# A change to a kernel

A Trainium2 kernel in raw Bass for eight cores. Each change is traced through the code before it is run; then its result is given, and at the end why.

## The inputs

From the reference program:

~~~python
D_MODEL = 1024
BATCH = 4
SEQ = 4096
DEPTH = 1
CHUNK = 64
Q_BLOCK = 128
N_HEADS = 8
HEAD_DIM = 64
V_DIM = 2 * HEAD_DIM
QK_WIDTH = N_HEADS * 2 * HEAD_DIM
ATTN_WIDTH = N_HEADS * V_DIM
CONV_CH = D_MODEL
CONV_WIDTH = 31
D_FF = 4 * D_MODEL
ROPE_THETA = 10000.0
LN_EPS = 1e-5
DEEPNORM_ALPHA = (2.0 * DEPTH) ** 0.25
DEEPNORM_BETA = (8.0 * DEPTH) ** -0.25
SPLIT_SIZES = (QK_WIDTH, QK_WIDTH, ATTN_WIDTH, 2 * CONV_CH, 2 * D_MODEL)
SPLIT_POINTS = tuple(int(v) for v in np.cumsum(SPLIT_SIZES)[:-1])
def setup_inputs(seed: int = 0) -> dict:
    key = jax.random.key(seed)
    ks = jax.random.split(key, 32)
    L, D = DEPTH, D_MODEL
    f32 = jnp.float32
    def nrm(k, shape, scale):
        return jax.random.normal(k, shape, f32) * scale
    x = jax.random.normal(ks[0], (BATCH, SEQ, D), f32)
    offset = jax.random.randint(ks[1], (BATCH, 1), 0, 1024, dtype=jnp.int32)
    positions = (offset + jnp.arange(SEQ, dtype=jnp.int32)[None, :]).astype(jnp.int32)
    s_in = D ** -0.5
    w_q = nrm(ks[2], (L, D, QK_WIDTH), s_in)
    w_k = nrm(ks[3], (L, D, QK_WIDTH), s_in)
    w_v = nrm(ks[4], (L, D, ATTN_WIDTH), s_in * DEEPNORM_BETA)
    w_glu = nrm(ks[5], (L, D, 2 * CONV_CH), s_in)
    w_gate = nrm(ks[6], (L, D, 2 * D), s_in)
    w_in = jnp.concatenate([w_q, w_k, w_v, w_glu, w_gate], axis=-1)
    return {
        "x": x,
        "positions": positions,
        "w_in": w_in,
        "b_glu": nrm(ks[7], (L, 2 * CONV_CH), 0.02),
        "b_gate": nrm(ks[8], (L, 2 * D), 0.02),
        "lambda_q1": nrm(ks[9], (L, HEAD_DIM), 0.1),
        "lambda_k1": nrm(ks[10], (L, HEAD_DIM), 0.1),
        "lambda_q2": nrm(ks[11], (L, HEAD_DIM), 0.1),
        "lambda_k2": nrm(ks[12], (L, HEAD_DIM), 0.1),
        "subln_g": 1.0 + nrm(ks[13], (L, V_DIM), 0.02),
        "dw_kernel": nrm(ks[14], (L, CONV_WIDTH, CONV_CH), CONV_WIDTH ** -0.5),
        "dw_bias": nrm(ks[15], (L, CONV_CH), 0.02),
        "conv_ln_g": 1.0 + nrm(ks[16], (L, CONV_CH), 0.02),
        "conv_ln_b": nrm(ks[17], (L, CONV_CH), 0.02),
        "w_pw2": nrm(ks[18], (L, CONV_CH, D), CONV_CH ** -0.5 * DEEPNORM_BETA),
        "b_pw2": nrm(ks[19], (L, D), 0.02),
        "w_out": nrm(ks[20], (L, D, D), D ** -0.5 * DEEPNORM_BETA),
        "ln1_g": 1.0 + nrm(ks[21], (L, D), 0.02),
        "ln1_b": nrm(ks[22], (L, D), 0.02),
        "w_ff1": nrm(ks[23], (L, D, D_FF), D ** -0.5),
        "w_ff2": nrm(ks[24], (L, D_FF, D), D_FF ** -0.5 * DEEPNORM_BETA),
        "ln2_g": 1.0 + nrm(ks[25], (L, D), 0.02),
        "ln2_b": nrm(ks[26], (L, D), 0.02),
    }
~~~

## The kernel

This version passes the check below. Parts that the changes do not touch are left out, as marked.

~~~python
import math
import numpy as np
from contextlib import ExitStack
import concourse.bass as bass
import concourse.mybir as mybir
from concourse.bass_utils import run_bass_kernel_spmd
F32 = mybir.dt.float32
BF16 = mybir.dt.bfloat16
I32 = mybir.dt.int32
AF = mybir.ActivationFunctionType
ALU = mybir.AluOpType
AX = mybir.AxisListType
D = 1024
KC = 8
SEQ = 4096
NB = 32
NO = 16
H = 8
TOK = 2048
LN_EPS = 1e-5
ALPHA = 2.0 ** 0.25
LAM_INIT = 0.8 - 0.6 * math.exp(0.0)
NPV = 312
NPR = 4480
PI = math.pi
NRB = 4
class Chain:
    def __init__(self, eng, sem):
        self.eng, self.sem, self.n = eng, sem, 0
    def mark(self, ins):
        ins.then_inc(self.sem, 1)
        self.n += 1
    def hold(self):
        self.eng.wait_ge(self.sem, self.n)
class Batch:
    def __init__(self, h, j, kind, slots, first, last, n, n_kind):
        self.h, self.j, self.kind, self.slots = h, j, kind, slots
        self.first, self.last = first, last
        self.n, self.n_kind = n, n_kind
        self.buf = n % 2
        self.jj = h * NO + j
def make_batches():
    heads, n, n_reg, n_own = [], 0, 0, 0
    for h in range(H):
        out = []
        for j in range(NO):
            cuts = [("r", list(range(s, min(s + 4, 2 * j)))) for s in range(0, 2 * j, 4)] + [("s", [2 * j, 2 * j + 1])]
            for i, (kind, slots) in enumerate(cuts):
                out.append(Batch(h, j, kind, slots, i == 0, i == len(cuts) - 1, n, n_reg if kind == "r" else n_own))
                n += 1
                if kind == "r":
                    n_reg += 1
                else:
                    n_own += 1
        heads.append(out)
    return heads
def attention_order(heads):
    order, pending = [], []
    def finish(keep):
        while len(pending) > keep:
            order.append(("finish",) + pending.pop(0))
    def proj(h, tb):
        order.append(("proj", h, tb))
        pending.append((h, tb))
    for tb in range(NB):
        proj(0, tb)
        finish(3)
    finish(0)
    for h in range(H):
        order.append(("load_qkv", h + 2))
        bs = heads[h]
        order.append(("qk", bs[0]))
        for i, b in enumerate(bs):
            order.append(("exp", b))
            if i + 1 < len(bs):
                order.append(("qk", bs[i + 1]))
            order.append(("pv", b))
            if b.first and h > 0:
                order.append(("att_t", h - 1, b.j))
            if b.first and h + 1 < H:
                finish(2)
                proj(h + 1, 2 * b.j)
            if b.last:
                order.append(("norm", b))
                if h + 1 < H:
                    finish(2)
                    proj(h + 1, 2 * b.j + 1)
        finish(0)
        if h > 0:
            order.append(("gates", h - 1))
        order.append(("head_end", h))
    for j in range(NO):
        order.append(("att_t", H - 1, j))
    order.append(("gates", H - 1))
    return order
class Prog:
    pass
def declare(nc, es):
    k = Prog()
    k.nc = nc
    dt = nc.dram_tensor
    k.xT = dt("xT", [D, SEQ], F32, kind="ExternalInput").ap()
    k.xhT = dt("xhT", [D, 512], F32, kind="ExternalInput").ap()
    k.xown = dt("xown", [TOK, D], F32, kind="ExternalInput").ap()
    k.pos_tm = dt("pos_tm", [128, NB], I32, kind="ExternalInput").ap()
    k.pos_blk = dt("pos_blk", [1, NB], I32, kind="ExternalInput").ap()
    k.w_in = dt("w_in", [D, 7168], F32, kind="ExternalInput").ap()
    k.w_pw2 = dt("w_pw2", [D, D], F32, kind="ExternalInput").ap()
    k.w_out = dt("w_out", [D, D], F32, kind="ExternalInput").ap()
    k.w_ff1 = dt("w_ff1", [D, 4096], F32, kind="ExternalInput").ap()
    k.w_ff2 = dt("w_ff2", [4096, D], F32, kind="ExternalInput").ap()
    k.pvec = dt("pvec", [128, NPV], F32, kind="ExternalInput").ap()
    k.prow = dt("prow", [1, NPR], F32, kind="ExternalInput").ap()
    k.ident_in = dt("ident", [128, 128], F32, kind="ExternalInput").ap()
    k.y = dt("y", [TOK, D], F32, kind="ExternalOutput").ap()
    def put(stack, name, shape, dtype):
        return stack.enter_context(nc.sbuf_tensor(name, shape, dtype))
    def pair(stack, name, shape, dtype, n=2):
        return [put(stack, "%s%d" % (name, i), shape, dtype) for i in range(n)]
    k.P8 = es.enter_context(nc.psum_tensor("P8", [128, 8, 512], F32))
    k.misc = k.P8[:, 7, :].bitcast(BF16)
    k.cm = put(es, "cm", [128, KC, TOK], BF16)
    k.pv = put(es, "pv", [128, NPV], F32)
    k.ident_f = put(es, "ident_f", [128, 128], F32)
    k.ident_b = put(es, "ident_b", [128, 128], BF16)
    k.ones_b = put(es, "ones_b", [128, 128], BF16)
    k.cst = put(es, "cst", [128, 8], F32)
    k.posi = put(es, "posi", [128, NB], I32)
    k.posbi = put(es, "posbi", [128, NB], I32)
    k.posf = put(es, "posf", [128, NB], F32)
    k.posbf = put(es, "posbf", [128, NB], F32)
    k.invf = put(es, "invf", [128, 32], F32)
    k.mb = put(es, "mb", [128, NO], F32)
    k.hv = put(es, "hv", [128, NO], F32)
    k.lamc = put(es, "lamc", [128, 8], F32)
    k.sg08 = put(es, "sg08", [128, 128], F32)
    ex = ExitStack()
    k.xT_bf = put(ex, "xT_bf", [128, KC, SEQ], BF16)
    k.cosT = put(ex, "cosT", [128, NB, 32], F32)
    k.sinT = put(ex, "sinT", [128, NB, 32], F32)
    k.xblk = [k.xT_bf[:, kk, :].rearrange("p (b t) -> p b t", t=128) for kk in range(KC)]
    eb = ExitStack()
    k.xh_bf = put(eb, "xh_bf", [128, KC, 512], BF16)
    eb1 = ExitStack()
    k.wgl = put(eb1, "wgl", [128, KC, 2048], BF16)
    k.diag = pair(eb1, "diag", [128, 31, 128], BF16)
    k.ubuf = pair(eb1, "ubuf", [128, NO, 160], BF16)
    k.sgb = pair(eb1, "sgb", [128, 512], F32)
    e0 = ExitStack()
    k.pr0 = put(e0, "pr0", [128, 384], F32)
    k.ang = put(e0, "ang", [128, NB, 32], F32)
    k.ang2 = put(e0, "ang2", [128, NB, 32], F32)
    k.angn = put(e0, "angn", [128, NB, 32], F32)
    k.angi = put(e0, "angi", [128, NB, 32], I32)
    k.lq = put(e0, "lq", [128, 128], F32)
    e0.close()
    eb1.close()
    eb2 = ExitStack()
    k.wpw = put(eb2, "wpw", [128, KC, D], BF16)
    k.ysq = pair(eb2, "ysq", [128, 512], BF16)
    k.mean = pair(eb2, "mean", [128, 512], F32)
    k.msq = pair(eb2, "msq", [128, 512], F32)
    k.rstd = pair(eb2, "rstd", [128, 512], F32)
    k.t1 = pair(eb2, "t1_", [128, 512], F32)
    k.zT = pair(eb2, "zT", [128, KC, 512], BF16)
    eb2.close()
    eb.close()
    ea = ExitStack()
    k.wqkv = pair(ea, "wqkv", [128, KC, 384], BF16)
    k.wg = put(ea, "wg", [128, KC, 256], BF16)
    k.KT = pair(ea, "KT", [128, SEQ], BF16)
    k.QT = pair(ea, "QT", [128, TOK], BF16)
    k.VX = pair(ea, "VX", [128, NB, 129], BF16)
    k.attT = put(ea, "attT", [128, TOK], BF16)
    k.PT = pair(ea, "PT", [128, 2, 512], BF16, 3)
    k.PTd = pair(ea, "PTd", [128, 2, 256], BF16)
    k.ra = pair(ea, "ra", [128, 256], F32, NRB)
    k.rb = pair(ea, "rb", [128, 256], F32, NRB)
    k.qk_tm = pair(ea, "qk_tm", [128, 256], BF16, NRB)
    k.Oc = pair(ea, "Oc", [128, 2, 132], F32)
    k.nst = pair(ea, "nst", [128, 8], F32)
    k.dd = pair(ea, "dd", [128, 128], F32)
    k.A16 = put(ea, "A16", [128, NO, 128], F32)
    k.ss16 = put(ea, "ss16", [128, 3, NO], F32)
    k.junk = put(ea, "junk", [128, 128], F32)
    k.att16 = put(ea, "att16", [128, NO, 128], BF16)
    k.sA = put(ea, "sA", [128, 512], F32)
    k.sC = put(ea, "sC", [128, 512], F32)
    ea.close()
    ex.close()
    et = ExitStack()
    k.pr = put(et, "pr", [128, 4096], F32)
    k.Wout = put(et, "Wout", [128, KC, D], BF16)
    k.W1 = pair(et, "W1_", [128, KC, 512], BF16)
    k.W2 = pair(et, "W2_", [128, 8, 512], BF16)
    k.xo = pair(et, "xo", [128, D], F32)
    k.r2 = put(et, "r2", [128, 4, D], F32)
    k.h1 = pair(et, "h1_", [128, 4, D], F32)
    k.h1b = put(et, "h1b", [128, D], BF16)
    k.h1T = put(et, "h1T", [128, KC, 512], BF16)
    k.hr = pair(et, "hr", [128, 512], F32)
    k.hidT = put(et, "hidT", [128, 32, 512], BF16)
    k.bst = pair(et, "bst", [128, 2, 6], F32)
    k.bmv = pair(et, "bmv", [128, 4], F32)
    et.close()
    k.s = {name: nc.alloc_semaphore(name) for name in (
        "d_init d_x d_xh d_wgl0 d_wgl1 d_wgl2 d_wgl3 d_wpw d_wqkv0 d_wqkv1 d_wg d_pr d_wout d_w10 d_w11 "
        "d_w20 d_w21 d_xo0 d_xo1 d_y0 d_y1 d_y2 d_y3 "
        "s_cst s_ang s_trig s_lam s_lexp s_consts "
        "s_glu s_sig s_u s_diag s_conv s_cm1 "
        "s_ysq s_stat s_norm s_sqrt s_t1 s_z s_pw2 s_cm2 "
        "s_ones s_proj s_rope s_qk s_miscq s_miscv s_score s_exp s_pv s_oc s_nrm s_hsq s_att16 "
        "s_gate s_sgA s_sgC s_merge "
        "s_mix s_res1 s_var s_std s_ln1 s_h1b s_tr s_h1T s_ff1 s_relu s_hid s_ff2 s_res2 s_ln2 "
        "s_dve").split()}
    return k
def own_tokens(k, kk, tg):
    return k.xblk[kk][:, 8 * tg + 1:8 * tg + 8:2, :]
def blocked(ap):
    return ap.rearrange("p (b t) -> p b t", t=128)
def misc_index(order):
    place = {}
    for item in order:
        if item[0] in ("finish", "att_t"):
            place[item] = len(place)
    return place
def program_sp(k):
    sp, s = k.nc.sync, k.s
    sp.dma_start(out=k.pv[:, :], in_=k.pvec[:, :]).then_inc(s["d_init"], 16)
    sp.dma_start(out=k.pr0[:, 0:128], in_=k.prow[0:1, 0:128].broadcast_to([128, 128])).then_inc(s["d_init"], 16)
    sp.dma_start(out=k.pr0[:, 128:384], in_=k.prow[0:1, 4224:4480].broadcast_to([128, 256])).then_inc(s["d_init"], 16)
    sp.dma_start(out=k.posi[:, :], in_=k.pos_tm[:, :]).then_inc(s["d_init"], 16)
    sp.dma_start(out=k.posbi[:, :], in_=k.pos_blk[0:1, :].broadcast_to([128, NB])).then_inc(s["d_init"], 16)
    sp.dma_start(out=k.ident_f[:, :], in_=k.ident_in[:, :]).then_inc(s["d_init"], 16)
    sp.wait_ge(s["s_merge"], 4 * H)
    sp.dma_start(out=k.pr[:, :], in_=k.prow[0:1, 128:4224].broadcast_to([128, 4096])).then_inc(s["d_pr"], 16)
    for tg in range(4):
        for tbl in range(4):
            tb = 4 * tg + tbl
            xs = tbl % 2
            if tb >= 2:
                sp.wait_ge(s["s_res1"], 2 * (tb - 1))
            sp.dma_start(out=k.xo[xs][:, :], in_=k.xown[tb * 128:(tb + 1) * 128, :]).then_inc(s["d_xo%d" % xs], 16)
        if tg > 0:
            store(k, tg - 1)
    store(k, 3)
    for tbl in range(4):
        sp.wait_ge(s["d_y%d" % tbl], 64)
def store(k, tg):
    sp, s = k.nc.sync, k.s
    for tbl in range(4):
        tb = 4 * tg + tbl
        sp.wait_ge(s["s_ln2"], tb + 1)
        sp.dma_start(out=k.y[tb * 128:(tb + 1) * 128, :], in_=k.r2[:, tbl, :]).then_inc(s["d_y%d" % tbl], 16)
def load_wgl(k, g4):
    k.nc.gpsimd.dma_start(
        out=k.wgl[:, :, g4 * 512:(g4 + 1) * 512],
        in_=k.w_in[:, 3072 + g4 * 512:3072 + (g4 + 1) * 512].rearrange("(k p) n -> p k n", p=128),
    ).then_inc(k.s["d_wgl%d" % g4], 16)
def load_wqkv(k, h):
    hb = h % 2
    for i, base in enumerate((0, 1024, 2048)):
        k.nc.gpsimd.dma_start(
            out=k.wqkv[hb][:, :, i * 128:(i + 1) * 128],
            in_=k.w_in[:, base + h * 128:base + (h + 1) * 128].rearrange("(k p) n -> p k n", p=128),
        ).then_inc(k.s["d_wqkv%d" % hb], 16)
def load_wg(k, h):
    for i, base in enumerate((5120, 6144)):
        k.nc.gpsimd.dma_start(
            out=k.wg[:, :, i * 128:(i + 1) * 128],
            in_=k.w_in[:, base + h * 128:base + (h + 1) * 128].rearrange("(k p) n -> p k n", p=128),
        ).then_inc(k.s["d_wg"], 16)
def load_w1(k, q):
    g, i = q % 8, q % 2
    k.nc.gpsimd.dma_start(
        out=k.W1[i][:, :, :], in_=k.w_ff1[:, g * 512:(g + 1) * 512].rearrange("(k p) n -> p k n", p=128),
    ).then_inc(k.s["d_w1%d" % i], 16)
def load_w2(k, q):
    hf, g8, i = (q % 8) // 4, q % 4, q % 2
    k.nc.gpsimd.dma_start(
        out=k.W2[i][:, :, :],
        in_=k.w_ff2[g8 * 1024:(g8 + 1) * 1024, hf * 512:(hf + 1) * 512].rearrange("(fl p) n -> p fl n", p=128),
    ).then_inc(k.s["d_w2%d" % i], 16)
def program_pool(k, order):
    po, s = k.nc.gpsimd, k.s
    po.dma_start(out=k.xh_bf[:, :, :], in_=k.xhT.rearrange("(k p) n -> p k n", p=128)).then_inc(s["d_xh"], 16)
    load_wgl(k, 0)
    load_wgl(k, 2)
    for kk in range(KC):
        for hf in range(2):
            po.dma_start(out=k.xT_bf[:, kk, hf * 2048:(hf + 1) * 2048],
                         in_=k.xT[kk * 128:(kk + 1) * 128, hf * 2048:(hf + 1) * 2048]).then_inc(s["d_x"], 16)
    load_wgl(k, 1)
    load_wgl(k, 3)
# ... lines 295 to 302 left out
    for hf in range(2):
        po.dma_start(out=k.wpw[:, :, hf * 512:(hf + 1) * 512],
                     in_=k.w_pw2[:, hf * 512:(hf + 1) * 512].rearrange("(k p) n -> p k n", p=128)
                     ).then_inc(s["d_wpw"], 16)
    po.wait_ge(s["s_cm1"], 32)
    for tg in range(4):
# ... lines 309 to 321 left out
    for item in order:
        if item[0] == "proj":
# ... lines 324 to 326 left out
            RA = k.ra[p % NRB][:, :].rearrange("p (c t d) -> p c t d", c=4, t=2)
            RB = k.rb[p % NRB][:, :].rearrange("p (c t d) -> p c t d", c=4, t=2)
            QK = k.qk_tm[p % NRB][:, :].rearrange("p (c t d) -> p c t d", c=4, t=2)
            po.wait_ge(s["s_rope"], p + 1)
            if p >= NRB:
                po.wait_ge(s["s_miscq"], k.fin_pe[p - NRB] + 1)
            po.tensor_tensor(out=QK[:, cs, 0, :], in0=RA[:, cs, 0, :], in1=RB[:, cs, 1, :], op=ALU.subtract)
            po.tensor_tensor(out=QK[:, cs, 1, :], in0=RB[:, cs, 0, :], in1=RA[:, cs, 1, :],
                             op=ALU.add).then_inc(s["s_qk"], 1)
        elif item[0] == "load_qkv" and item[1] < H:
            po.wait_ge(s["s_proj"], NB * (item[1] - 1))
            load_wqkv(k, item[1])
        elif item[0] == "gates" and item[1] + 1 < H:
            po.wait_ge(s["s_gate"], 8 * (item[1] + 1))
            load_wg(k, item[1] + 1)
    po.wait_ge(s["s_merge"], 4 * H)
    for hf in range(2):
        po.dma_start(out=k.Wout[:, :, hf * 512:(hf + 1) * 512],
                     in_=k.w_out[:, hf * 512:(hf + 1) * 512].rearrange("(k p) n -> p k n", p=128)
                     ).then_inc(s["d_wout"], 16)
    load_w1(k, 0)
    load_w1(k, 1)
    load_w2(k, 0)
    load_w2(k, 1)
    for tg in range(4):
# ... lines 352 to 361 left out
def program_pe(k, order):
    pe, s, P8 = k.nc.tensor, k.s, k.P8
    pe.wait_ge(s["d_xh"], 16)
    for c in range(KC):
        if c == 0:
            pe.wait_ge(s["d_wgl0"], 16)
            pe.wait_ge(s["d_wgl2"], 16)
        if c == 4:
            pe.wait_ge(s["d_wgl1"], 16)
            pe.wait_ge(s["d_wgl3"], 16)
        for grp in range(5):
            g = c * 5 + grp
            if g == 1:
                pe.wait_ge(s["d_x"], 256)
            if g >= 2:
                pe.wait_ge(s["s_u"], g - 1)
# ... lines 378 to 388 left out
        for tg in range(4):
# ... lines 390 to 395 left out
                               k.ubuf[c % 2][:, 4 * tg:4 * tg + 4, 2 + t:2 + t + 128], start=(t == 0), stop=(t == 30))
            mm.then_inc(s["s_conv"], 1)
    pe.wait_ge(s["s_cm1"], 32)
    def stats(tg):
        if tg >= 1:
            pe.wait_ge(s["s_norm"], tg)
        for c in range(KC):
            i = tg * KC + c
            pe.matmul(P8[:, 6, :], k.ones_b[:, :], k.cm[:, c, tg * 512:(tg + 1) * 512], start=(c == 0), stop=(c == KC - 1))
            pe.wait_ge(s["s_ysq"], i + 1)
            pe.matmul(P8[:, 7, :], k.ones_b[:, :], k.ysq[c % 2][:, :], start=(c == 0),
                      stop=(c == KC - 1)).then_inc(s["s_stat"], 1)
    stats(0)
    stats(1)
    for tg in range(4):
        if tg + 2 < 4:
            stats(tg + 2)
        if tg == 0:
            pe.wait_ge(s["d_wpw"], 32)
        pe.wait_ge(s["s_z"], 8 * tg + 8)
        for dc in range(KC):
            o = tg * KC + dc
            if o >= 2:
                pe.wait_ge(s["s_cm2"], o - 1)
            for c in range(KC):
                mm = pe.matmul(P8[:, o % 2, :], k.wpw[:, c, dc * 128:(dc + 1) * 128], k.zT[tg % 2][:, c, :],
                               start=(c == 0), stop=(c == KC - 1))
            mm.then_inc(s["s_pw2"], 1)
    place = misc_index(order)
    for i in range(2):
        pe.wait_ge(s["s_cm2"], 32)
    gated = 0
    for item in order:
        if item[0] == "proj":
            _, h, tb = item
            p = h * NB + tb
            c0 = 0 if tb % 2 else 128
            if tb == 0:
                pe.wait_ge(s["d_wqkv%d" % (h % 2)], 48 * (h // 2 + 1))
            if p >= 1:
                pe.wait_ge(s["s_rope"], p)
            for kk in range(KC):
                mm = pe.matmul(P8[:, 6, c0:384], k.xT_bf[:, kk, tb * 128:(tb + 1) * 128], k.wqkv[h % 2][:, kk, c0:384],
                               start=(kk == 0), stop=(kk == KC - 1))
            mm.then_inc(s["s_proj"], 1)
        elif item[0] == "finish":
            _, h, tb = item
            p = h * NB + tb
            pe.wait_ge(s["s_qk"], p + 1)
            if place[item] >= 1:
                pe.wait_ge(s["s_miscv"], place[item])
            mm = pe.transpose(k.misc[:, 0:128], k.qk_tm[p % NRB][:, 128:256], k.ident_b[:, :])
            if tb % 2:
                mm = pe.transpose(k.misc[:, 128:256], k.qk_tm[p % NRB][:, 0:128], k.ident_b[:, :])
            mm.then_inc(s["s_miscq"], 1)
        elif item[0] == "att_t":
            _, h, j = item
            pe.wait_ge(s["s_att16"], h * NO + j + 1)
            pe.wait_ge(s["s_miscv"], place[item])
            pe.transpose(k.misc[:, 256:384], k.att16[:, j, :], k.ident_b[:, :]).then_inc(s["s_miscq"], 1)
        elif item[0] == "qk":
            b = item[1]
            pe.wait_ge(s["s_miscv"], place[("finish", b.h, max(2 * b.j + 1, b.slots[-1]))] + 1)
            if b.n >= 2:
                pe.wait_ge(s["s_exp"], b.n - 1)
            if gated:
                pe.wait_ge(s["s_sgC"], 4 * gated)
            for c in range(2):
                for i, sl in enumerate(b.slots):
                    mm = pe.matmul(P8[:, 2 * b.buf + c, i * 128:(i + 1) * 128],
                                   k.KT[b.h % 2][64 * c:64 * c + 64, sl * 128:(sl + 1) * 128],
                                   k.QT[b.h % 2][64 * c:64 * c + 64, b.j * 128:(b.j + 1) * 128], start=True, stop=True)
            mm.then_inc(s["s_score"], 1)
        elif item[0] == "pv":
            b = item[1]
            pt = k.PT[b.n_kind % 3] if b.kind == "r" else k.PTd[b.n_kind % 2]
            pe.wait_ge(s["s_exp"], b.n + 1)
            if b.first and b.jj >= 2:
                pe.wait_ge(s["s_oc"], b.jj - 1)
            if b.n == 0:
                pe.wait_ge(s["s_ones"], 2)
            for c in range(2):
                for i, sl in enumerate(b.slots):
                    mm = pe.matmul(P8[:, 4 + b.jj % 2, c * 129:(c + 1) * 129], pt[:, c, i * 128:(i + 1) * 128],
                                   k.VX[b.h % 2][:, sl, 0:129], start=(b.first and c == 0 and i == 0), stop=False,
                                   skip_group_check=True)
            mm.then_inc(s["s_pv"], 1)
        elif item[0] == "gates":
            h = item[1]
            pe.wait_ge(s["d_wg"], 32 * (h + 1))
            pe.wait_ge(s["s_exp"], k.n_batches_to[min(h + 2, H)])
            for tg in range(4):
                if tg >= 2:
                    pe.wait_ge(s["s_sgC"], 4 * h + tg - 1)
                for half in range(2):
                    bank = P8[:, 2 * (tg % 2) + half, :]
                    for kk in range(KC):
                        mm = pe.matmul(blocked(bank), k.wg[:, kk, half * 128:(half + 1) * 128], own_tokens(k, kk, tg),
                                       start=(kk == 0), stop=(kk == KC - 1))
                    mm.then_inc(s["s_gate"], 1)
            gated = h + 1
    pe.wait_ge(s["d_wout"], 32)
    def mix(tg):
        for tbl in range(4):
            tb = 4 * tg + tbl
            for hf in range(2):
                i = 2 * tb + hf
                bank = P8[:, 4 + i % 4, :]
                if tg == 0:
                    pe.wait_ge(s["s_merge"], 4 * H)
                if i >= 4:
                    pe.wait_ge(s["s_res1"], i - 3)
                if tbl < 2 and tg >= 1:
                    pe.wait_ge(s["s_relu"], 32 * tg)
                    pe.wait_ge(s["s_h1T"], 4 * tg)
                for c in range(KC):
                    mm = pe.matmul(bank, k.cm[:, c, tb * 128:(tb + 1) * 128], k.Wout[:, c, hf * 512:(hf + 1) * 512],
                                   start=(c == 0), stop=(c == KC - 1))
                mm.then_inc(s["s_mix"], 1)
    def turn(tg):
        for tbl in range(4):
            tb = 4 * tg + tbl
            bank = P8[:, 6 + tbl % 2, :].bitcast(BF16)
            pe.wait_ge(s["s_h1b"], tb + 1)
            pe.wait_ge(s["s_res1"], 8 * tg + 8)
            if tbl >= 2:
                pe.wait_ge(s["s_h1T"], tb - 1)
            for c in range(KC):
                mm = pe.transpose(bank[:, c * 128:(c + 1) * 128], k.h1b[:, c * 128:(c + 1) * 128], k.ident_b[:, :])
            mm.then_inc(s["s_tr"], 1)
    def ff1(tg):
        pe.wait_ge(s["s_h1T"], 4 * tg + 4)
        pe.wait_ge(s["s_res1"], 8 * tg + 8)
        for f in range(32):
            n, q = tg * 32 + f, tg * 8 + f // 4
            if f % 4 == 0:
                pe.wait_ge(s["d_w1%d" % (q % 2)], 16 * (q // 2 + 1))
            if n >= 2:
                pe.wait_ge(s["s_relu"], n - 1)
            for c in range(KC):
                mm = pe.matmul(P8[:, 4 + f % 2, :], k.W1[q % 2][:, c, (f % 4) * 128:(f % 4 + 1) * 128], k.h1T[:, c, :],
                               start=(c == 0), stop=(c == KC - 1))
            mm.then_inc(s["s_ff1"], 1)
    def ff2(tg, hf):
        for g8 in range(4):
            q = tg * 8 + hf * 4 + g8
            pe.wait_ge(s["d_w2%d" % (q % 2)], 16 * (q // 2 + 1))
            pe.wait_ge(s["s_hid"], 32 * tg + 8 * g8 + 8)
            if g8 == 0 and q >= 8:
                pe.wait_ge(s["s_res2"], 4 * (q // 4))
            if g8 == 0 and q == 4:
                pe.wait_ge(s["s_res2"], 4)
            for tbl in range(4):
                for fl in range(8):
                    mm = pe.matmul(P8[:, tbl, :], k.hidT[:, 8 * g8 + fl, tbl * 128:(tbl + 1) * 128], k.W2[q % 2][:, fl, :],
                                   start=(g8 == 0 and fl == 0), stop=(g8 == 3 and fl == 7))
            mm.then_inc(s["s_ff2"], 1)
    mix(0)
    turn(0)
    for tg in range(4):
# ... lines 556 to 562 left out
def program_act(k, order):
    ac, s, P8, cst, pv = k.nc.scalar, k.s, k.P8, k.cst, k.pv
# ... lines 565 to 570 left out
    ac.activation(out=k.lamc[:, 2:4], in_=k.lamc[:, 0:2], func=AF.Exp, bias=cst[:, 0:1],
                  scale=1.0).then_inc(s["s_lexp"], 1)
    ac.wait_ge(s["d_init"], 96)
    ac.wait_ge(s["s_consts"], 1)
    for c in range(KC):
# ... lines 576 to 582 left out
        for tg in range(4):
# ... lines 584 to 587 left out
    def norm(tg):
        ac.wait_ge(s["s_norm"], tg + 1)
        ac.activation(out=k.msq[tg % 2][:, :], in_=k.msq[tg % 2][:, :], func=AF.Sqrt, bias=cst[:, 2:3],
                      scale=1.0).then_inc(s["s_sqrt"], 1)
        if tg >= 2:
            ac.wait_ge(s["s_pw2"], 8 * (tg - 1))
        for c in range(KC):
            i = tg * KC + c
            ac.wait_ge(s["s_t1"], i + 1)
            ac.activation(out=k.zT[tg % 2][:, c, :], in_=k.t1[c % 2][:, :], func=AF.Silu, bias=pv[:, 48 + c:49 + c],
                          scale=pv[:, 40 + c:41 + c]).then_inc(s["s_z"], 1)
    norm(0)
    for tg in range(4):
# ... lines 601 to 608 left out
    for item in order:
        if item[0] == "exp":
# ... lines 611 to 619 left out
            else:
# ... lines 621 to 628 left out
                ac.activation(out=pt[64:128, :, 192:256], in_=st[64:128, :, 192:256], func=AF.Exp,
                              bias=cst[64:128, 0:1], scale=0.125).then_inc(s["s_exp"], 1)
        elif item[0] == "norm":
            b = item[1]
            ac.wait_ge(s["s_pv"], b.n + 1)
            if b.jj >= 2:
                ac.wait_ge(s["s_nrm"], b.jj - 1)
            ac.copy(out=k.Oc[b.jj % 2][:, :, 0:129],
                    in_=P8[:, 4 + b.jj % 2, 0:258].rearrange("p (c v) -> p c v", c=2)).then_inc(s["s_oc"], 1)
        elif item[0] == "gates":
            h = item[1]
            for tg in range(4):
                ac.wait_ge(s["s_gate"], 8 * h + 2 * tg + 1)
                if h + tg:
                    ac.wait_ge(s["s_merge"], 4 * h + tg)
                ac.activation(out=k.sA[:, :], in_=P8[:, 2 * (tg % 2), :], func=AF.Sigmoid, bias=pv[:, 16 + h:17 + h],
                              scale=1.0).then_inc(s["s_sgA"], 1)
                ac.wait_ge(s["s_gate"], 8 * h + 2 * tg + 2)
                ac.activation(out=k.sC[:, :], in_=P8[:, 2 * (tg % 2) + 1, :], func=AF.Sigmoid, bias=pv[:, 24 + h:25 + h],
                              scale=1.0).then_inc(s["s_sgC"], 1)
        elif item[0] == "head_end":
            h = item[1]
            ac.wait_ge(s["s_nrm"], NO * (h + 1))
            ac.activation(out=k.ss16[:, 1, :], in_=k.ss16[:, 0, :], func=AF.Sqrt, bias=cst[:, 2:3],
                          scale=1.0 / 128.0).then_inc(s["s_hsq"], 1)
    ac.wait_ge(s["s_merge"], 4 * H)
    def std(n):
        ac.wait_ge(s["s_var"], n + 1)
        ac.activation(out=k.bmv[n % 2][:, 2:3], in_=k.bmv[n % 2][:, 1:2], func=AF.Sqrt, bias=cst[:, 2:3],
                      scale=1.0).then_inc(s["s_std"], 1)
    def turn(tg):
        for tbl in range(4):
            tb = 4 * tg + tbl
            ac.wait_ge(s["s_ln1"], tb + 1)
            if tb >= 1:
                ac.wait_ge(s["s_tr"], tb)
            ac.copy(out=k.h1b[:, :], in_=k.h1[tg % 2][:, tbl, :]).then_inc(s["s_h1b"], 1)
            ac.wait_ge(s["s_tr"], tb + 1)
            if tg >= 1 and tbl == 0:
                ac.wait_ge(s["s_ff1"], 32 * tg)
            ac.copy(out=k.h1T[:, :, tbl * 128:(tbl + 1) * 128],
                    in_=P8[:, 6 + tbl % 2, :].bitcast(BF16).rearrange("p (c t) -> p c t", t=128)).then_inc(s["s_h1T"], 1)
# ... lines 671 to 673 left out
    for tg in range(4):
# ... lines 675 to 687 left out
def program_dve(k, order):
    ve, s, P8, pv = k.nc.vector, k.s, k.P8, k.pv
    own = Chain(ve, s["s_dve"])
    ve.wait_ge(s["s_cst"], 1)
    ve.wait_ge(s["d_init"], 96)
    ve.tensor_copy(out=k.ident_b[:, :], in_=k.ident_f[:, :])
    ve.tensor_copy(out=k.posf[:, :], in_=k.posi[:, :])
    own.mark(ve.tensor_copy(out=k.posbf[:, :], in_=k.posbi[:, :]))
# ... lines 696 to 698 left out
    own.mark(ve.tensor_tensor(out=k.ang[:, :, :], in0=k.posf[:, :].unsqueeze(2).broadcast_to([128, NB, 32]),
                              in1=k.invf[:, :].unsqueeze(1).to_broadcast([128, NB, 32]), op=ALU.mult))
# ... lines 701 to 704 left out
        own.mark(ve.tensor_scalar(out=k.angi[:, :, :], in0=k.ang[:, :, :], scalar1=1.0 / (2 * PI), scalar2=None, op0=ALU.mult))
        own.hold()
        own.mark(ve.tensor_copy(out=k.angn[:, :, :], in_=k.angi[:, :, :]))
# ... lines 708 to 710 left out
        own.mark(ve.scalar_tensor_tensor(out=k.ang2[:, :, :], in0=k.angn[:, :, :], scalar=-c1, in1=k.ang[:, :, :],
                                         op0=ALU.mult, op1=ALU.add))
        own.hold()
        own.mark(ve.scalar_tensor_tensor(out=k.ang2[:, :, :], in0=k.angn[:, :, :], scalar=-c2, in1=k.ang2[:, :, :],
                                         op0=ALU.mult, op1=ALU.add))
        own.hold()
        ve.tensor_scalar(out=k.ang2[:, :, :], in0=k.ang2[:, :, :], scalar1=-3.141592, scalar2=3.141592,
                         op0=ALU.max, op1=ALU.min).then_inc(s["s_ang"], 1)
    ve.tensor_tensor(out=k.lq[:, 0:64], in0=k.pr0[:, 128:192], in1=k.pr0[:, 192:256], op=ALU.mult)
    own.mark(ve.tensor_tensor(out=k.lq[:, 64:128], in0=k.pr0[:, 256:320], in1=k.pr0[:, 320:384], op=ALU.mult))
    own.hold()
    ve.reduce_sum(out=k.lamc[:, 0:1], in_=k.lq[:, 0:64], axis=AX.X)
    ve.reduce_sum(out=k.lamc[:, 1:2], in_=k.lq[:, 64:128], axis=AX.X).then_inc(s["s_lam"], 1)
    ve.wait_ge(s["s_lexp"], 1)
    own.mark(ve.tensor_tensor(out=k.lamc[:, 4:5], in0=k.lamc[:, 2:3], in1=k.lamc[:, 3:4], op=ALU.subtract))
    own.hold()
    ve.tensor_scalar(out=k.lamc[:, 5:6], in0=k.lamc[:, 4:5], scalar1=-1.0, scalar2=-LAM_INIT, op0=ALU.mult, op1=ALU.add)
    ve.tensor_scalar(out=k.sg08[:, :], in0=k.pr0[:, 0:128], scalar1=1.0 - LAM_INIT, scalar2=None, op0=ALU.mult)
    pb2 = k.posbf[:, :].rearrange("p (j t) -> p j t", t=2)
    own.mark(ve.tensor_tensor(out=k.mb[:, :], in0=pb2[:, :, 0], in1=pb2[:, :, 1], op=ALU.is_gt))
    own.hold()
    ve.tensor_scalar(out=k.mb[:, :], in0=k.mb[:, :], scalar1=-30000.0, scalar2=None, op0=ALU.mult)
    own.mark(ve.tensor_reduce(out=k.lamc[:, 6:7], in_=k.posbf[:, :], axis=AX.X, op=ALU.min))
    own.hold()
    ve.tensor_scalar(out=k.hv[:, :], in0=pb2[:, :, 1], scalar1=k.lamc[:, 6:7], scalar2=None,
                     op0=ALU.is_gt).then_inc(s["s_consts"], 1)
    ve.wait_ge(s["s_consts"], 1)
    ve.wait_ge(s["s_trig"], 2)
    for c in range(KC):
# ... lines 740 to 746 left out
        for grp in range(5):
# ... lines 748 to 750 left out
            if grp == 0:
# ... lines 752 to 755 left out
                ve.tensor_tensor(out=ub[:, :, 0:32], in0=ub[:, :, 0:32],
                                 in1=k.hv[:, :].unsqueeze(2).broadcast_to([128, NO, 32]), op=ALU.mult)
            else:
                tg = grp - 1
                ve.scalar_tensor_tensor(out=ub[:, 4 * tg:4 * tg + 4, 32:160], in0=blocked(ga), scalar=pv[:, c:c + 1],
                                        in1=blocked(sg), op0=ALU.add, op1=ALU.mult).then_inc(s["s_u"], 1)
    def norm_a(tg):
        i = tg % 2
        ve.wait_ge(s["s_stat"], 8 * tg + 8)
        own.mark(ve.tensor_copy(out=k.mean[i][:, :], in_=P8[:, 6, :]))
        own.hold()
        own.mark(ve.tensor_tensor(out=k.msq[i][:, :], in0=P8[:, 6, :], in1=k.mean[i][:, :], op=ALU.mult))
        own.hold()
        ve.tensor_tensor(out=k.msq[i][:, :], in0=P8[:, 7, :], in1=k.msq[i][:, :], op=ALU.subtract).then_inc(s["s_norm"], 1)
    def norm_b(tg):
        i = tg % 2
        ve.wait_ge(s["s_sqrt"], tg + 1)
        own.mark(ve.reciprocal(out=k.rstd[i][:, :], in_=k.msq[i][:, :]))
        own.hold()
        for c in range(KC):
            n = tg * KC + c
            tt = k.t1[c % 2]
            if n >= 2:
                ve.wait_ge(s["s_z"], n - 1)
            own.mark(ve.tensor_tensor(out=tt[:, :], in0=k.cm[:, c, tg * 512:(tg + 1) * 512], in1=k.mean[i][:, :],
                                      op=ALU.subtract))
            own.hold()
            ve.tensor_tensor(out=tt[:, :], in0=tt[:, :], in1=k.rstd[i][:, :], op=ALU.mult).then_inc(s["s_t1"], 1)
    norm_a(0)
    norm_b(0)
    norm_a(1)
    for tg in range(4):
        if tg + 1 < 4:
            norm_b(tg + 1)
        if tg + 2 < 4:
            norm_a(tg + 2)
    place = misc_index(order)
    for item in order:
        if item[0] == "proj":
            _, h, tb = item
            p = h * NB + tb
            c0 = 0 if tb % 2 else 128
            nco = 4 if tb % 2 else 2
            cs = slice(4 - nco, 4)
            pps = P8[:, 6, :]
            T = pps[:, c0:256].rearrange("p (c t d) -> p c t d", c=nco, t=2)
            cosb = k.cosT[:, tb, :].unsqueeze(1).unsqueeze(1).to_broadcast([128, nco, 2, 32])
            sinb = k.sinT[:, tb, :].unsqueeze(1).unsqueeze(1).to_broadcast([128, nco, 2, 32])
            RA = k.ra[p % NRB][:, :].rearrange("p (c t d) -> p c t d", c=4, t=2)
            RB = k.rb[p % NRB][:, :].rearrange("p (c t d) -> p c t d", c=4, t=2)
            ve.wait_ge(s["s_proj"], p + 1)
            ve.tensor_copy(out=k.VX[h % 2][:, tb, 0:128], in_=pps[:, 256:384])
            if p >= NRB:
                ve.wait_ge(s["s_qk"], p - NRB + 1)
            ve.tensor_tensor(out=RA[:, cs], in0=T, in1=cosb, op=ALU.mult)
            ve.tensor_tensor(out=RB[:, cs], in0=T, in1=sinb, op=ALU.mult).then_inc(s["s_rope"], 1)
        elif item[0] == "finish":
            _, h, tb = item
            ve.wait_ge(s["s_miscq"], place[item] + 1)
            mm = ve.tensor_copy(out=k.KT[h % 2][:, tb * 128:(tb + 1) * 128], in_=k.misc[:, 0:128])
            if tb % 2:
                mm = ve.tensor_copy(out=k.QT[h % 2][:, (tb // 2) * 128:(tb // 2 + 1) * 128], in_=k.misc[:, 128:256])
            mm.then_inc(s["s_miscv"], 1)
        elif item[0] == "att_t":
            _, h, j = item
            ve.wait_ge(s["s_miscq"], place[item] + 1)
            ve.tensor_copy(out=k.attT[:, j * 128:(j + 1) * 128], in_=k.misc[:, 256:384]).then_inc(s["s_miscv"], 1)
        elif item[0] == "norm":
            b = item[1]
            oc, st, d = k.Oc[b.jj % 2], k.nst[b.jj % 2], k.dd[b.jj % 2]
            ve.wait_ge(s["s_oc"], b.jj + 1)
            own.mark(ve.reciprocal(out=st[:, 0:2], in_=oc[:, :, 128]))
            own.hold()
            own.mark(ve.tensor_tensor(out=st[:, 2:3], in0=st[:, 1:2], in1=k.lamc[:, 5:6], op=ALU.mult))
            own.hold()
            own.mark(ve.tensor_scalar(out=d[:, :], in0=oc[:, 0, 0:128], scalar1=st[:, 0:1], scalar2=None, op0=ALU.mult))
            own.hold()
            own.mark(ve.scalar_tensor_tensor(out=k.A16[:, b.j, :], in0=oc[:, 1, 0:128], scalar=st[:, 2:3], in1=d[:, :],
                                             op0=ALU.mult, op1=ALU.add))
            own.hold()
            ve.scalar_tensor_tensor(out=k.junk[:, :], in0=k.A16[:, b.j, :], scalar=1.0, in1=k.A16[:, b.j, :],
                                    op0=ALU.mult, op1=ALU.mult, accum_out=k.ss16[:, 0, b.j:b.j + 1]).then_inc(s["s_nrm"], 1)
        elif item[0] == "head_end":
            h = item[1]
            ve.wait_ge(s["s_hsq"], h + 1)
            own.mark(ve.reciprocal(out=k.ss16[:, 2, :], in_=k.ss16[:, 1, :]))
            own.hold()
            if h >= 1:
                ve.wait_ge(s["s_miscq"], place[("att_t", h - 1, NO - 1)] + 1)
            for j in range(NO):
                ve.scalar_tensor_tensor(out=k.att16[:, j, :], in0=k.A16[:, j, :], scalar=k.ss16[:, 2, j:j + 1],
                                        in1=k.sg08[:, :], op0=ALU.mult, op1=ALU.mult).then_inc(s["s_att16"], 1)
        elif item[0] == "gates":
            h = item[1]
            ve.wait_ge(s["s_miscv"], place[("att_t", h, NO - 1)] + 1)
            for tg in range(4):
                sl = slice(tg * 512, (tg + 1) * 512)
                ve.wait_ge(s["s_sgA"], 4 * h + tg + 1)
                ve.tensor_tensor(out=k.sA[:, :], in0=k.sA[:, :], in1=k.attT[:, sl], op=ALU.mult)
                ve.wait_ge(s["s_sgC"], 4 * h + tg + 1)
                own.mark(ve.tensor_tensor(out=k.sC[:, :], in0=k.sC[:, :], in1=k.cm[:, h, sl], op=ALU.mult))
                own.hold()
                ve.tensor_tensor(out=k.cm[:, h, sl], in0=k.sA[:, :], in1=k.sC[:, :], op=ALU.add).then_inc(s["s_merge"], 1)
    ve.wait_ge(s["s_merge"], 4 * H)
    ve.wait_ge(s["d_pr"], 16)
    def layer_norm(n, row, g, b, done):
        st, mv = k.bst[n % 2], k.bmv[n % 2]
        ve.bn_stats(out=st[:, 0, :], in_=row[:, 0:512])
        own.mark(ve.bn_stats(out=st[:, 1, :], in_=row[:, 512:1024]))
        own.hold()
        ve.bn_aggr(out=mv[:, 0:2], in_=st[:, :, :].rearrange("p a b -> p (a b)")).then_inc(s["s_var"], 1)
        ve.wait_ge(s["s_std"], n + 1)
        own.mark(ve.reciprocal(out=mv[:, 3:4], in_=mv[:, 2:3]))
        own.hold()
        own.mark(ve.tensor_scalar(out=row, in0=row, scalar1=mv[:, 0:1], scalar2=mv[:, 3:4], op0=ALU.subtract, op1=ALU.mult))
        own.hold()
        own.mark(ve.tensor_tensor(out=row, in0=row, in1=g, op=ALU.mult))
        own.hold()
        ve.tensor_tensor(out=row, in0=row, in1=b, op=ALU.add).then_inc(done, 1)
    def res1(tg):
        for tbl in range(4):
            tb = 4 * tg + tbl
            ve.wait_ge(s["d_xo%d" % (tbl % 2)], 16 * (tb // 2 + 1))
            for hf in range(2):
                hs = slice(hf * 512, (hf + 1) * 512)
                ve.wait_ge(s["s_mix"], 2 * tb + hf + 1)
                ve.scalar_tensor_tensor(out=k.h1[tg % 2][:, tbl, hs], in0=k.xo[tbl % 2][:, hs], scalar=ALPHA,
                                        in1=P8[:, 4 + (2 * tb + hf) % 4, :], op0=ALU.mult,
                                        op1=ALU.add).then_inc(s["s_res1"], 1)
    def ln1(tg):
        for tbl in range(4):
            tb = 4 * tg + tbl
            ve.wait_ge(s["s_res1"], 2 * tb + 2)
            layer_norm(tbl if tg == 0 else 4 + 8 * (tg - 1) + tbl, k.h1[tg % 2][:, tbl, :], k.pr[:, 0:1024],
                       k.pr[:, 1024:2048], s["s_ln1"])
    def res2(tg, hf):
        hs = slice(hf * 512, (hf + 1) * 512)
        ve.wait_ge(s["s_ff2"], 8 * tg + 4 * hf + 4)
        for tbl in range(4):
            if tg >= 1 and hf == 0:
                ve.wait_ge(s["d_y%d" % tbl], 16 * tg)
            ve.scalar_tensor_tensor(out=k.r2[:, tbl, hs], in0=k.h1[tg % 2][:, tbl, hs], scalar=ALPHA, in1=P8[:, tbl, :],
                                    op0=ALU.mult, op1=ALU.add).then_inc(s["s_res2"], 1)
    res1(0)
    ln1(0)
    for tg in range(4):
        for f in range(32):
            ve.wait_ge(s["s_relu"], tg * 32 + f + 1)
            if f == 0 and tg >= 1:
                ve.wait_ge(s["s_ff2"], 8 * tg)
            ve.tensor_tensor(out=k.hidT[:, f, :], in0=k.hr[f % 2][:, :], in1=k.hr[f % 2][:, :],
# ... lines 907 to 916 left out
def build_program():
# ... lines 918 to 921 left out
    order = attention_order(heads)
# ... lines 923 to 925 left out
    k.n_batches_to = [sum(len(bs) for bs in heads[:h]) for h in range(H + 1)]
    place = misc_index(order)
    k.fin_pe = [place[("finish", p // NB, p % NB)] for p in range(H * NB)]
    program_sp(k)
    program_pool(k, order)
# ... lines 931 to 934 left out
def ctx_order(half):
    if half == 1:
        return list(range(NB))
    o = []
    for i in range(0, NB, 2):
        o += [i + 1, i]
    return o
def make_in_maps(inp):
# ... lines 943 to 960 left out
    for core in range(8):
        b, half = core // 2, core % 2
        order = ctx_order(half)
        tok_idx = np.concatenate([np.arange(g * 128, (g + 1) * 128) for g in order])
        xb = x[b]
        xT = np.ascontiguousarray(xb[tok_idx].T)
        own_blocks = [2 * j + half for j in range(NO)]
        own_idx = np.concatenate([np.arange(g * 128, (g + 1) * 128) for g in own_blocks])
        xown = np.ascontiguousarray(xb[own_idx])
        xh = np.zeros((NO * 32, D), dtype=np.float32)
        for j, g in enumerate(own_blocks):
            if g > 0:
# ... lines 973 to 976 left out
        pos_blk = np.ascontiguousarray(pos_ctx.reshape(NB, 128)[:, 0].reshape(1, NB)).astype(np.int32)
        maps.append(dict(xT=xT, xhT=xhT, xown=xown, pos_tm=pos_tm, pos_blk=pos_blk, w_in=w_in, w_pw2=w_pw2,
                         w_out=w_out, w_ff1=w_ff1, w_ff2=w_ff2, pvec=pvec, prow=prow, ident=ident))
    return maps
def kernel(**inputs):
    maps = make_in_maps(inputs)
    nc = build_program()
    res = run_bass_kernel_spmd(nc, maps, core_ids=list(range(8)))
    out = np.zeros((4, SEQ, D), dtype=np.float32)
    for core in range(8):
        b, half = core // 2, core % 2
        yc = np.asarray(res.results[core]["y"], dtype=np.float32)
        for j in range(NO):
            g = 2 * j + half
            out[b, g * 128:(g + 1) * 128] = yc[j * 128:(j + 1) * 128]
    return out
~~~

## The check

Each version is built for the chip and then run in the instruction-level simulator with its race detector on. The run must end, and the outputs must be finite and agree with the reference within bounds. A version can fail by a data race, a semaphore race, a deadlock, NaN or inf, wrong values, a read of memory that it has not written, or a refusal by the build. The simulator fills memory that was never written with NaN and refuses most reads of bytes that still belong to an earlier tile.

## Change 1, to the kernel above

~~~diff
--- before.py
+++ after.py
@@ -75,8 +75,6 @@
             if i + 1 < len(bs):
                 order.append(("qk", bs[i + 1]))
             order.append(("pv", b))
-            if b.first and h > 0:
-                order.append(("att_t", h - 1, b.j))
             if b.first and h + 1 < H:
                 finish(2)
                 proj(h + 1, 2 * b.j)
@@ -89,8 +87,6 @@
         if h > 0:
             order.append(("gates", h - 1))
         order.append(("head_end", h))
-    for j in range(NO):
-        order.append(("att_t", H - 1, j))
     order.append(("gates", H - 1))
     return order
 class Prog:
@@ -204,7 +200,7 @@
     k.bmv = pair(et, "bmv", [128, 4], F32)
     et.close()
     k.s = {name: nc.alloc_semaphore(name) for name in (
-        "d_init d_x d_xh d_wgl0 d_wgl1 d_wgl2 d_wgl3 d_wpw d_wqkv0 d_wqkv1 d_wg d_pr d_wout d_w10 d_w11 "
+        "d_init d_x d_xh d_wgl0 d_wgl1 d_wgl2 d_wgl3 d_wpw d_wqkv0 d_wqkv1 d_wg d_att d_pr d_wout d_w10 d_w11 "
         "d_w20 d_w21 d_xo0 d_xo1 d_y0 d_y1 d_y2 d_y3 "
         "s_cst s_ang s_trig s_lam s_lexp s_consts "
         "s_glu s_sig s_u s_diag s_conv s_cm1 "
@@ -221,7 +217,7 @@
 def misc_index(order):
     place = {}
     for item in order:
-        if item[0] in ("finish", "att_t"):
+        if item[0] == "finish":
             place[item] = len(place)
     return place
 def program_sp(k):
@@ -232,6 +228,12 @@
     sp.dma_start(out=k.posi[:, :], in_=k.pos_tm[:, :]).then_inc(s["d_init"], 16)
     sp.dma_start(out=k.posbi[:, :], in_=k.pos_blk[0:1, :].broadcast_to([128, NB])).then_inc(s["d_init"], 16)
     sp.dma_start(out=k.ident_f[:, :], in_=k.ident_in[:, :]).then_inc(s["d_init"], 16)
+    for h in range(H):
+        sp.wait_ge(s["s_att16"], NO * (h + 1))
+        if h:
+            sp.wait_ge(s["s_merge"], 4 * h)
+        sp.dma_start_transpose(out=k.attT[:, :].rearrange("p (j t) -> p j t", t=128),
+                               in_=k.att16[:, :, :].rearrange("p j d -> p (j d)")).then_inc(s["d_att"], 16)
     sp.wait_ge(s["s_merge"], 4 * H)
     sp.dma_start(out=k.pr[:, :], in_=k.prow[0:1, 128:4224].broadcast_to([128, 4096])).then_inc(s["d_pr"], 16)
     for tg in range(4):
@@ -448,11 +450,6 @@
             if tb % 2:
                 mm = pe.transpose(k.misc[:, 128:256], k.qk_tm[p % NRB][:, 0:128], k.ident_b[:, :])
             mm.then_inc(s["s_miscq"], 1)
-        elif item[0] == "att_t":
-            _, h, j = item
-            pe.wait_ge(s["s_att16"], h * NO + j + 1)
-            pe.wait_ge(s["s_miscv"], place[item])
-            pe.transpose(k.misc[:, 256:384], k.att16[:, j, :], k.ident_b[:, :]).then_inc(s["s_miscq"], 1)
         elif item[0] == "qk":
             b = item[1]
             pe.wait_ge(s["s_miscv"], place[("finish", b.h, max(2 * b.j + 1, b.slots[-1]))] + 1)
@@ -816,10 +813,6 @@
             if tb % 2:
                 mm = ve.tensor_copy(out=k.QT[h % 2][:, (tb // 2) * 128:(tb // 2 + 1) * 128], in_=k.misc[:, 128:256])
             mm.then_inc(s["s_miscv"], 1)
-        elif item[0] == "att_t":
-            _, h, j = item
-            ve.wait_ge(s["s_miscq"], place[item] + 1)
-            ve.tensor_copy(out=k.attT[:, j * 128:(j + 1) * 128], in_=k.misc[:, 256:384]).then_inc(s["s_miscv"], 1)
         elif item[0] == "norm":
             b = item[1]
             oc, st, d = k.Oc[b.jj % 2], k.nst[b.jj % 2], k.dd[b.jj % 2]
@@ -841,13 +834,13 @@
             own.mark(ve.reciprocal(out=k.ss16[:, 2, :], in_=k.ss16[:, 1, :]))
             own.hold()
             if h >= 1:
-                ve.wait_ge(s["s_miscq"], place[("att_t", h - 1, NO - 1)] + 1)
+                ve.wait_ge(s["d_att"], 16 * h)
             for j in range(NO):
                 ve.scalar_tensor_tensor(out=k.att16[:, j, :], in0=k.A16[:, j, :], scalar=k.ss16[:, 2, j:j + 1],
                                         in1=k.sg08[:, :], op0=ALU.mult, op1=ALU.mult).then_inc(s["s_att16"], 1)
         elif item[0] == "gates":
             h = item[1]
-            ve.wait_ge(s["s_miscv"], place[("att_t", h, NO - 1)] + 1)
+            ve.wait_ge(s["d_att"], 16 * (h + 1))
             for tg in range(4):
                 sl = slice(tg * 512, (tg + 1) * 512)
                 ve.wait_ge(s["s_sgA"], 4 * h + tg + 1)
~~~

### Trace

1. The diff, hunk by hunk.
 - `attention_order`: removes both emissions of `("att_t", h, j)`, inside the batch loop and in the final loop over NO.
 - `declare`: adds the semaphore `d_att`.
 - `misc_index`: counts only `finish` items.
 - `program_sp`: adds eight rounds of waits on `s_att16` and `s_merge`, then `dma_start_transpose` from `att16` [128, 2048] to `attT` viewed [128, 16, 128], incrementing `d_att` by 16.
 - `program_pe`: drops the `att_t` branch, which wrote bank 7 columns 256:384.
 - `program_dve`: drops the `att_t` copy; `head_end` and `gates` now wait on `d_att`.

2. Renumbering of `s_miscq` and `s_miscv`. Does each wait still name a reachable count? Only `finish` now increments either one, once each on PE and on DVE. The first `finish` has place 0; its PE branch skips the wait, increments `s_miscq` to 1, and DVE waits for `place[item] + 1` = 1. The second waits for `s_miscv` >= 1, which the first copy supplies. The last has place 255 and waits for 255. Finish items number H * NB = 256, so both semaphores end at 256. `k.fin_pe` is built from the same `misc_index`, so Pool's `fin_pe[p - NRB] + 1` follows the new numbers. The `qk` wait uses `place[("finish", ...)] + 1`, also new. No printed line still indexes an `att_t` key. The counts agree.

3. Waits removed with the PE branch: `s_att16` and `s_miscv`. Did any later PE write need them? In bank 7, each `finish` waits for all earlier copies through `s_miscv`, so PE writing and DVE reading that bank do not meet. Bank 6 keeps `s_rope`. Banks 0 to 3 in `gates` keep `s_exp` at `n_batches_to[min(h + 2, H)]` and `s_sgC`. Banks 4 and 5 keep `s_oc`. In `mix(0)`, banks 4 to 7 are taken only after `s_merge` >= 32, which DVE reaches after all its misc copies and after the last `s_oc`. Each remaining bank reuse carries its own wait.

4. Source ordering. DVE `head_end` writes `att16` in 16 instructions, each incrementing `s_att16`. SP round h waits for 16(h+1): 16 for h=0, 64 for h=3, 128 for h=7. Can the next head overwrite `att16` while the DMA reads it? `head_end` h=1 waits for `d_att` >= 16, h=4 for 64, h=7 for 112. These are the full counts of all previous transposes. The Trainium skill's DMA page says that the full 16 means all data has landed, and landing requires the source to have been read. WAR on `att16` is closed.

5. Destination ordering. DVE `gates` h reads `attT` after `d_att` >= 16(h+1): 16, 64, 128 for h=0, 3, 7. The DMA of head h overwrites `attT` after `s_merge` >= 4h, which is incremented by the final adds of `gates` h-1. The `sA` multiplies that read `attT` precede those adds on DVE; the chained `own.hold()` before each add waits for a later DVE instruction than that multiply. For h=7 the wait is 28, meaning that gates 0 to 6 are done. RAW and WAR are both covered.

6. Can two transposes share `d_att` in flight, so that a count is met by the wrong DMA? Round h needs `s_merge` >= 4h, and `gates` h-1 itself waited for `d_att` >= 16h. So round h starts only after round h-1 has posted its full 16. At `head_end` h the value is exactly 16h, since round h waits for the `s_att16` that this item has yet to produce. No partial sum is ambiguous, and only one transpose is in flight.

7. Is there a wait cycle? DVE order near head h is `gates` h-1, then `head_end` h. Head 0: `head_end` 0 needs no `d_att`; it raises `s_att16` to 16 and SP issues. Head 1: `gates` 0 waits for 16, merges to 4; `head_end` 1 raises `s_att16` to 32; SP round 1 needs 32 and 4. Last: `gates` 6 gives 28, `head_end` 7 gives 128, SP issues, and `gates` 7 waits for 128 and merges to 32. PE `gates` needs neither `att16` nor `attT`. SP's later loads already stood behind `s_merge` >= 32, so the new waits delay nothing earlier. No cycle.

8. Region reuse. `attT` and `att16` lie in `ea`, which overlays the convolution phase buffers. The first DMA into `attT` follows `s_att16` >= 16, which follows `s_hsq`, `s_nrm`, `s_pv` and the attention matmuls; these stand on PE behind `s_cm2` >= 32. PE's loads of `wgl` and `wpw` were awaited before. At the end, `pr` and `Wout` wait for `s_merge` >= 32, which DVE reaches only after `d_att` >= 128. Both ends are ordered.

9. Is the operand legal? The skill's DMA page asks for SP or ACT, an SBUF destination, a 2-byte dtype, partitions a multiple of 16 and 32-byte alignment. The issuer is SP, both tensors are BF16 in SBUF and partitions are 128. Tensor sizes ahead in the stack are multiples of 32 bytes: `pv` 1248, `cst` 32, `lamc` 32, `VX` 8256, `Oc` 1056, `nst` 32, `ss16` 192. If packed in order, alignment holds. The destination view steps only elements in later dims, so partitions come from dim 0. Plain Pool DMAs beside one transpose stream are allowed by that same page.

10. Values. The source is `in[t, j*128+d]`; the full transpose has row `j*128+d` and column t. The destination [128, 16, 128] has partition d, block j, column t when row blocks of 128 go to the middle dim. The removed code wrote `attT[d, j*128+t]` from `att16[t, j, d]`, the same address. The 3-D destination blocking is the natural reading of matching sizes, though the skill does not spell out this form. Data stays BF16, with no new rounding.

11. Left-out lines in `program_act`, `program_pool` and `build_program` could in principle use an old key, but the printed uses are all consistent.

12. Weighing: no race, cycle or unwritten read was found. The riskiest new access is the transpose's write of `attT` against the gate reads, closed by `sp.wait_ge(s["s_merge"], 4 * h)` on one side and `ve.wait_ge(s["d_att"], 16 * (h + 1))` on the other. What remains is whether the builder takes an SBUF source with a 3-D blocked destination. The forecast is a pass, with refusal by the build as the main residual risk.

Verdict before the run: it passes the check (chance of passing: 79 in 100).

### Result

The version failed with a data race.

~~~text
PsumBankConflict: PSUM bank conflict (core 0): PE WRITE(P8) and the earlier Activation READ(P8) both use PSUM bank 0, partitions 0-31, and nothing orders them: the earlier instruction is Activation instruction #1227 and engine PE is only synchronized with Activation instructions through #1226.
Prior Instruction I-24361 : ACT Activation out=[dt.float32@sA_set:[[512, 128], [1, 512]]] in=[dt.float32@P8_set:[[4096, 128], [1, 512]], dt.float32@pv_set+22:[[312, 128], [1, 1]], 1, 0] func=ActivationFunctionType.Sigmoid  update:S[s_sgA]++1
Current Instruction I-18496 :  PE Matmult out=[dt.float32@P8_set:[[4096, 128], [1, 512]]] in=[dt.bfloat16@xT_bf_set+128:[[32768, 128], [256, 4], [1, 128]], dt.bfloat16@wg_set:[[2048, 128], [1, 128]]] start_tensor_calc=True stop_tensor_calc=False tile_size=(128, 128) tile_position=(0, 0) 
~~~

## Trying a fix

The prior instruction is Activation #1227, a Sigmoid into `sA` with bias `pv`+22 = 16 + 6, so `gates` 6. PE is synchronized only through #1226, which fits the `sC` read of tg 1: PE's last wait there, at tg 3, is `s_sgC` >= 26. #1227 is then tg 2's read of bank 0. The PE write reads `xT_bf`+128, block 1, hence tg 0, of `gates` 7. Between them no `qk` runs its `gated` wait, `s_exp` names the same total for both heads, and the new order drops the final `att_t` items. Their `s_att16` wait led through `head_end` 7 behind DVE `gates` 6. A repair must make tg 0 and tg 1 wait for the previous gates' last readers; extending the existing `s_sgC` guard covers banks 0 to 3.

~~~diff
--- before.py
+++ after.py
@@ -483,5 +483,5 @@
             pe.wait_ge(s["s_exp"], k.n_batches_to[min(h + 2, H)])
             for tg in range(4):
-                if tg >= 2:
+                if 4 * h + tg >= 2:
                     pe.wait_ge(s["s_sgC"], 4 * h + tg - 1)
                 for half in range(2):
~~~

For `gates` 7, tg 0 now waits for 27, after tg 2 of `gates` 6 has been read from banks 0 and 1; tg 1 waits for 28 and frees banks 2 and 3. These counts come from earlier gates that do not need PE's new work, so no cycle arises. Heads 1 to 6 already met the counts at `qk`. The residual risk is a hidden fault in the last transpose or its values. Chance of passing: 88 in 100.

The patched version passed the check.

The pass confirms that the extended guard orders `gates` 7 behind `gates` 6, and that the transpose builds and gives values within bounds in the simulator; the patched version was not run on a chip. The patch cures the fault: it adds the missing wait and keeps the whole change. For heads 1 to 6 the new waits are already met at `qk`. It gives up only the unordered overlap of `gates` 7 with `gates` 6. No other printed place needs the same mend.

## Why change 1 failed

The deciding rule is the one on the Trainium skill's PSUM page: guard PSUM by bank and quadrant whenever two engines use it. By that page, an actual overlap on a chip raises `PSUM_COLLISION` and corrupts reads. Whether timing would produce the overlap there was not run.

Before the change, the sixteen `att_t` items of head 7 protected these banks: PE's wait for `s_att16` >= 113 could pass only after DVE's `gates` 6 had waited for all its Sigmoids.

The trace in hindsight. Step 3 went wrong: "Banks 0 to 3 in `gates` keep `s_exp` at `n_batches_to[min(h + 2, H)]` and `s_sgC`", ending "Each remaining bank reuse carries its own wait." It assumed that these waits cover every tg and every reader. The printed `if tg >= 2:` exempts tg 0 and 1, and `s_exp` does not count the Sigmoids.

The same step named the removed `s_att16` wait but did not ask what it ordered indirectly. Writing out PE's item list at the tail, and asking which wait at h 7, tg 0 covers the last readers of each bank in `gates` 6, would have shown the gap.

Step 7's "PE `gates` needs neither `att16` nor `attT`" is true, but it was used only against a deadlock. It also means that, between `gates` 6 and `gates` 7, no wait of PE led back through DVE's `gates` 6 any more.

Step 8's "PE's loads of `wgl` and `wpw`" is loose: Pool issues those loads and PE waits for them. Step 12's "What remains is whether the builder takes an SBUF source with a 3-D blocked destination" was false: the patched version passed with that same transpose, and what remained open was the reuse of banks 0 to 3 at the tail.

To carry over. When a change removes the work between two uses of the same PSUM banks, trace what its waits ordered indirectly, and recheck the first writes of the later use, the last loop trip included, against the last reads of the earlier one.
